# A change to a kernel

A Trainium2 kernel in Tile for eight cores. Each change is traced through the code before it is run; then its result is given, and at the end why.

## The inputs

From the reference program:

~~~python
D_MODEL = 1024
BATCH = 1
SEQ = 1024
DEPTH = 1
GRID_W = 64
CTX_LEN = 256
N_MOD = 6
D_MIX = D_MODEL
D_REC = D_MIX // 2
REC_HEADS = 8
REC_HEAD_DIM = D_REC // REC_HEADS
CONV_W = 4
LRU_C = 8.0
D_POOL = D_MIX // 4
POOL_WINDOWS = (2, 4, 8, 16)
POOL_GROUP = D_POOL // len(POOL_WINDOWS)
D_FOUR = D_MIX - D_REC - D_POOL
FOUR_HEADS = 4
FOUR_HEAD_DIM = D_FOUR // FOUR_HEADS
D_IN = 2 * D_REC + D_POOL + D_FOUR
N_GROUPS = 4
EXPERTS_PER_GROUP = 4
N_EXPERTS = N_GROUPS * EXPERTS_PER_GROUP
TOP_K_EXPERT = 2
D_EXPERT = 512
EPS = 1e-6
kernel_name = 'hybrid_rglru_pool_fourier_hmoe_dit'
~~~

The reference program's inputs, by name, type and shape, before any split over the cores:

~~~text
x: bfloat16 [1, 1024, 1024]
c: bfloat16 [1, 1024]
ctx: bfloat16 [1, 256, 1024]
c_ctx: bfloat16 [1024]
mod_w: bfloat16 [1, 1024, 6144]
mod_b: bfloat16 [1, 6144]
norm_mix_g: bfloat16 [1, 1024]
norm_ffn_g: bfloat16 [1, 1024]
w_in: bfloat16 [1, 1024, 1536]
conv_w: bfloat16 [1, 4, 512]
conv_b: bfloat16 [1, 512]
rec_gate_a_w: bfloat16 [1, 2, 8, 64, 64]
rec_gate_a_b: bfloat16 [1, 2, 512]
rec_gate_x_w: bfloat16 [1, 2, 8, 64, 64]
rec_gate_x_b: bfloat16 [1, 2, 512]
rec_lambda: bfloat16 [1, 2, 512]
pool_w: bfloat16 [1, 4, 64, 64]
pool_scale: bfloat16 [1, 256]
fourier_w: bfloat16 [1, 4, 64, 64]
w_out: bfloat16 [1, 1024, 1024]
router_group_w: bfloat16 [1, 1024, 4]
router_group_b: bfloat16 [1, 4]
router_expert_w: bfloat16 [1, 1024, 16]
router_expert_b: bfloat16 [1, 16]
expert_w_gate: bfloat16 [1, 16, 1024, 512]
expert_w_up: bfloat16 [1, 16, 1024, 512]
expert_w_down: bfloat16 [1, 16, 512, 1024]
final_norm_g: bfloat16 [1024]
~~~

## The kernel

This version passes the check below. Parts that the changes do not touch are left out, as marked.

~~~python
from contextlib import ExitStack
import numpy as np
import concourse.bass as bass
from concourse import mybir
from concourse.replica_groups import PhysicalAddress, get_dma_mask_from_physical, logical_to_physical_core_id
ALL = ("core_a", "core_b", "hbm")
GRP = ("core_a", "core_b")
CAP = 64
def input_shard_spec():
    return {
        "x": (None, ALL, None),
        "ctx": (None, ALL, None),
        "c": (None, ALL),
        "c_ctx": (ALL,),
        "mod_w": (None, ALL, None),
        "conv_w": (None, None, ALL),
        "conv_b": (None, ALL),
        "rec_gate_a_w": (None, None, ALL, None, None),
        "rec_gate_a_b": (None, None, ALL),
        "rec_gate_x_w": (None, None, ALL, None, None),
        "rec_gate_x_b": (None, None, ALL),
        "rec_lambda": (None, None, ALL),
# ... lines 23 to 26 left out
def _tables():
    p = np.arange(128)[:, None]
    k = np.arange(1024)[None, :]
    th = 2 * np.pi * ((k * p) % 1024) / 1024
    cosm = np.cos(th).reshape(128, 128, 8).transpose(0, 2, 1)
    sinm = np.sin(th).reshape(128, 128, 8).transpose(0, 2, 1)
    trig = np.stack([cosm, sinm], axis=1)
    thi = trig.astype(np.float16)
    trig = np.stack([thi, (trig - thi).astype(np.float16)], axis=1)
    d = np.arange(64)
    ph = 2 * np.pi * ((d[:, None] * d[None, :]) % 64) / 64
# ... lines 38 to 44 left out
    for g, w in enumerate((2, 4, 8, 16)):
        def band(n):
            t = np.arange(n)
            lo = np.clip(t - w // 2, 0, n)
            hi = np.clip(t + (w - w // 2), 0, n)
            return ((t[:, None] >= lo[None, :]) & (t[:, None] < hi[None, :])).astype(np.float32), hi - lo
        rb, rc = band(16)
        cb, ccn = band(64)
        cnt = (rc[:, None] * ccn[None, :]).reshape(1024).astype(np.float32)
        bm[g] = np.einsum("ab,cd->acbd", rb, cb).reshape(1024, 1024) - np.diag(cnt)
        ic[g] = 1.0 / cnt
    return trig, dq, bm, ic
def kernel(tc, ins, outs):
    nc = tc.nc
    BF, F32, F16, I32 = mybir.dt.bfloat16, mybir.dt.float32, mybir.dt.float16, mybir.dt.int32
    A, OP, AX = mybir.ActivationFunctionType, mybir.AluOpType, mybir.AxisListType
# ... lines 61 to 70 left out
    t_iota = nc.inline_tensor(
        np.tile(np.arange(CAP, dtype=np.float32), (128, 16)).astype(bfnp), name="t_iota")
# ... lines 73 to 75 left out
    V, S, P = nc.vector, nc.scalar, nc.gpsimd
    def act(out, in_, func=A.Copy, **kw):
        return S.activation(out=out, in_=in_, func=func, **kw)
    def exchange(out, in_, **kw):
        with tc.collective(replica_groups=G8, shared_outs=[out], sems=1) as cc:
            (r,) = cc.sems
            inc = cc.remote_dma_broadcast_einops(out, in_, remote_sem=r, **kw)
            cc.wait_inc(r, inc, acquire=[out])
        return cc
    def after(inst, *deps):
        for d in deps:
            if d is not None:
                tc.add_manual_dep(inst.ins, d.ins.name, mybir.DependencyInfo(
                    mybir.DependencyClass.Sync, mybir.DependencyReason.DATA), reason="order")
        return inst
    def order(inst, *deps):
        for d in deps:
            if d is not None:
                tc.add_manual_dep(inst.ins, d.ins.name, mybir.DependencyInfo(
                    mybir.DependencyClass.NoSync, mybir.DependencyReason.DATA), reason="order")
        return inst
    perm = tc.sbuf_pool(name="perm", bufs=1)
    psum = tc.psum_pool(name="ps", bufs=8)
    with perm as pp, psum as ps:
        def bank(shape=(128, 512), dt=F32, name="bk"):
            return ps.tile(list(shape), dt, name=name, tag="bk")
        def warm(n):
            pw_ = bank()
            for _ in range(n):
                mm(pw_[:], lhsT=wo[:, 0, 0:128], rhs=wo[:, 0, 0:512], start=True, stop=True)
        def rowvec(vi, dep=None, mm_dep=None):
            pv = [bank() for _ in range(2)]
            for k in range(8):
                order(mm(pv[k // 4][:, (k % 4) * 128:(k % 4 + 1) * 128], lhsT=m2h[:, vi, k:k + 1].broadcast_to([128, 128]),
                         rhs=idb[:], start=True, stop=True), mm_dep)
            for n in range(2):
                after(act(bcv[vi][:, n * 512:(n + 1) * 512], pv[n][:]), dep)
        idf = pp.tile([128, 128], F32, name="idf")
        idb = pp.tile([128, 128], BF, name="idb")
        onesf = pp.tile([128, 128], F32, name="onesf")
        onesb = pp.tile([128, 128], F16, name="onesb")
        m2h = pp.tile([128, 5, 8], F16, name="m2h")
        mhalf = pp.tile([128, 16], F32, name="mhalf")
        vec = pp.tile([128, 128], F32, name="vec")
        wo = pp.tile([128, 8, 1024], BF, name="wo")
        wrf = pp.tile([128, 8, 20], F32, name="wrf")
        rbias = pp.tile([128, 20], F32, name="rbias")
        bcg = pp.tile([128, 1024], BF, name="bcg")
        bcr = pp.tile([128, 2, 1024], BF, name="bcr")
        bcv = {1: bcr[:, 0], 2: bcr[:, 1], 3: bcg[:]}
        fgb = pp.tile([128, 1024], BF, name="fgb")
        xh = pp.tile([128, 1024], BF, name="xh")
        yrecv = pp.tile([128, 8, 2, 128], F16, name="yrecv")
        xl = [pp.tile([128, 4, 160], BF, name="xl%d" % h) for h in range(2)]
        g1c = pp.tile([128, 8], F32, name="g1c")
        tri = pp.tile([128, 128], BF, name="tri")
        iota = pp.tile([128, 16, CAP], BF, name="iota")
        with tc.sbuf_pool(name="stA", bufs=1) as pa, ExitStack() as stack:
            mw = pp.tile([128, 6144], BF, name="mw", tag="t3")
            stg = pa.tile([64, 128], BF, name="stg")
            stb = pa.tile([32, 128], BF, name="stb")
            ch = pa.tile([32, 1024], BF, name="ch")
            cT = pa.tile([128, 2], BF, name="cT")
# ... lines 139 to 147 left out
            nc.sync.dma_start(out=cT[:, 0:1], in_=ins["c"].rearrange("o p -> p o"))
            nc.scalar.dma_start(out=cT[:, 1:2], in_=ins["c_ctx"][:].unsqueeze(1))
            nc.sync.dma_start(out=mw[:, 0:1024], in_=ins["mod_w"][0, :, 0:1024])
            nc.scalar.dma_start(out=mw[:, 1024:2048], in_=ins["mod_w"][0, :, 1024:2048])
# ... lines 152 to 158 left out
            wi = pa.tile([128, 8, 128], BF, name="wi")
            wi2 = pa.tile([128, 8, 128], BF, name="wi2")
# ... lines 161 to 165 left out
            gab = pa.tile([128, 64], BF, name="gab")
            gxb = pa.tile([128, 64], BF, name="gxb")
            nc.sync.dma_start(out=gab[:], in_=ins["rec_gate_a_w"].rearrange("o d h i j -> (o d h i) j"))
            nc.sync.dma_start(out=gxb[:], in_=ins["rec_gate_x_w"].rearrange("o d h i j -> (o d h i) j"))
            pwf = pa.tile([128, 64], BF, name="pwf")
            nc.sync.dma_start(out=pwf[0:64, 0:32], in_=ins["fourier_w"][0, 0])
            nc.sync.dma_start(out=pwf[64:128, 0:32], in_=ins["pool_w"][0, 0])
            xTt = pp.tile([128, 2, 8, 4, 160], BF, name="xTt", tag="t1")
            xTa = [xTt[:, h] for h in range(2)]
            rcv1 = pa.tile([128, 8, 16, 2], F32, name="rcv1")
            rcv2 = pa.tile([128, 8, 32, 1], F32, name="rcv2")
            rbc = pa.tile([128, 8, 160], F32, name="rbc")
# ... lines 178 to 180 left out
            def xchg(out, in_, **kw):
                r = slots.pop(0)
                inc = cc.remote_dma_broadcast_einops(out, in_, remote_sem=r, **kw)
                trig = cc.last_trigger
                cc.wait_inc(r, inc, acquire=[out])
                return trig
            V.memset(onesf[:], 1.0)
            V.memset(onesb[:], 1.0)
            P.memset(mhalf[:], -0.5)
            c32 = pa.tile([128, 2], F32, name="c32")
            sc = pa.tile([128, 8], F32, name="sc")
# ... lines 192 to 194 left out
            cs = pa.tile([128, 2, 2], F16, name="cs")
            V.tensor_scalar(out=cs[:, :, 0], in0=sc[:, 2:4], scalar1=0.5, scalar2=None, op0=OP.mult)
            V.scalar_tensor_tensor(out=cs[:, :, 1], in0=sc[:, 2:4], scalar=0.5, in1=cs[:, :, 0], op0=OP.mult, op1=OP.subtract)
            def mod_part(rcv, ct0, nct, ncv, name):
                pm = bank((128, nct, ncv, 2), F32)
                for ct in range(nct):
                    mm(pm[:, ct], lhsT=mw[:, (ct0 + ct) * 128:(ct0 + ct + 1) * 128], rhs=cs[:, 0:ncv], start=True, stop=True)
                snd = pa.tile([128, nct, ncv], F32, name=name + "s", tag="snd")
                V.tensor_reduce(out=snd[:], in_=pm[:], axis=AX.X, op=OP.add)
                return xchg(rcv[:], snd[:], repeat="R p a c -> S p R a c")
            def mod_sum(rcv, ct0, nct, ncv, name):
                res = pa.tile([128, nct, ncv], F32, name=name)
                V.tensor_reduce(out=res[:], in_=rcv[:].rearrange("p r a c -> p a c r"), axis=AX.X, op=OP.add)
                V.tensor_tensor(out=res[:], in0=res[:],
                                in1=vec[:, ct0:ct0 + nct].unsqueeze(2).broadcast_to([128, nct, ncv]), op=OP.add)
                return res
            mod_part(rcv1, 0, 16, 2, "mod1")
            for h in range(2):
# ... lines 213 to 222 left out
            ss = pa.tile([128, 8], F32, name="ss")
            junk = pa.tile([128, 1024], BF, name="junk", tag="jk")
# ... lines 225 to 229 left out
            rdg = pa.tile([128, 160], F32, name="rdg", tag="rw")
# ... lines 231 to 235 left out
            rls = pa.tile([128, 160], F32, name="rls")
# ... lines 237 to 239 left out
            def bulk(out, in_, small=False):
                d = after(nc.sync.dma_start(out=out, in_=in_), chain[-2])
                if not small:
                    chain.append(d)
                return d
            bulk(mw[:, 2048:4096], ins["mod_w"][0, :, 2048:4096])
            bulk(mw[:, 4096:6144], ins["mod_w"][0, :, 4096:6144])
            dqt = pa.tile([64, 8, 2, 64], F32, name="dqt", tag="dq")
            bulk(dqt[:], t_dq[:, :])
            trg = pa.tile([128, 2, 2, 8, 128], F16, name="trg")
            bulk(trg[:, 0], t_trig[:, 0:2048])
            bulk(trg[:, 1], t_trig[:, 2048:4096])
            gli = pa.tile([128, 1024], F32, name="gli")
            gel, icb = gli[0:64, :], gli
            bulk(icb[64:96, :], t_ic[bass.ds(grp, 1), :].partition_broadcast(32), small=True)
            bmt = pa.tile([128, 8, 1024], BF, name="bmt", tag="t2")
# ... lines 256 to 260 left out
            wr = pa.tile([128, 8, 20], BF, name="wr")
            bulk(wr[:, :, 0:4], ins["router_group_w"][0].rearrange("(k p) e -> p k e", p=128), small=True)
            bulk(wr[:, :, 4:20], ins["router_expert_w"][0].rearrange("(k p) e -> p k e", p=128), small=True)
            rb = pa.tile([128, 20], BF, name="rb")
            bulk(rb[:, 0:4], ins["router_group_b"][0:1, :].partition_broadcast(128), small=True)
            bulk(rb[:, 4:20], ins["router_expert_b"][0:1, :].partition_broadcast(128), small=True)
            bulk(tri[:], t_tri[:, :], small=True)
            bulk(iota[:].rearrange("p a b -> p (a b)"), t_iota[:, :])
            bulk(fgb[:], ins["final_norm_g"][:].unsqueeze(0).partition_broadcast(128))
            wu = pp.tile([128, 2, 8, 512], BF, name="wu")
            for e in range(2):
# ... lines 272 to 279 left out
            for _ in range(10):
                order(mm(pw_[:], lhsT=idb[:], rhs=xh[:, 0:512], start=True, stop=True), t_mm)
            V.tensor_copy(out=vec[:, 64:96], in_=tpb[:])
            lam = vec[:, 73:74]
            sv = pa.tile([128, 16], F32, name="sv")
            V.tensor_scalar(out=sv[:, 0:1], in0=lam, scalar1=-1.0, scalar2=0.0, op0=OP.mult, op1=OP.max)
            V.scalar_tensor_tensor(out=sv[:, 1:2], in0=lam, scalar=-1.0, in1=lam, op0=OP.mult, op1=OP.min)
            act(sv[:, 2:3], sv[:, 1:2], A.Exp)
            V.tensor_scalar(out=sv[:, 3:4], in0=sv[:, 2:3], scalar1=1.0, scalar2=None, op0=OP.add)
            act(sv[:, 4:5], sv[:, 3:4], A.Ln)
            V.tensor_scalar(out=sv[:, 5:6], in0=sv[:, 3:4], scalar1=-1.0, scalar2=1e-30, op0=OP.add, op1=OP.max)
            V.reciprocal(out=sv[:, 6:7], in_=sv[:, 5:6])
            V.tensor_tensor(out=sv[:, 7:8], in0=sv[:, 4:5], in1=sv[:, 6:7], op=OP.mult)
# ... lines 293 to 301 left out
            gs = pa.tile([128, 8, 2], F32, name="gs")
            V.scalar_tensor_tensor(out=gs[:], in0=mod1[:, 8:16], scalar=1.0,
                                   in1=vec[:, 48:56].unsqueeze(2).broadcast_to([128, 8, 2]), op0=OP.add, op1=OP.mult)
            whl = pa.tile([128, 2, 8, 128], F16, name="whl", tag="a1")
            whl2 = pa.tile([128, 2, 8, 128], F16, name="whl2", tag="a2")
            whc = pa.tile([128, 2, 8, 64], F16, name="whc", tag="a3")
# ... lines 308 to 312 left out
            sh = pa.tile([128, 8, 2, 2], F16, name="sh")
# ... lines 314 to 318 left out
            def zmm(pz, mt, n, ks):
                for k in ks:
                    for h in range(2):
                        mm(pz[:], lhsT=(whl, whl2)[mt][:, h, k], rhs=xTa[k // 4][:, n * 4:n * 4 + 4, k % 4, 32:160],
                           start=(k == 0 and h == 0), stop=(k == 7 and h == 1))
            def zc(half):
                for k in range(half * 4, half * 4 + 4):
                    for h in range(2):
                        mm(pzc[:], lhsT=whc[:, h, k], rhs=xTa[half][:, :, k % 4, 0:32], start=(k == 0 and h == 0), stop=(k == 7 and h == 1))
            for half in range(2):
                zc(half)
# ... lines 330 to 335 left out
            zb = pa.tile([128, 2, 2], F32, name="zb")
            V.tensor_reduce(out=zb[:], in_=pb[:].rearrange("p m h c -> p m c h"), axis=AX.X, op=OP.add)
            mod_part(rcv2, 16, 32, 1, "mod2")
            wd = pp.tile([128, 2, 4, 1024], BF, name="wd", tag="t3")
# ... lines 340 to 342 left out
            pw32 = pa.tile([128, 32], F32, name="pw32")
            after(V.tensor_copy(out=pw32[:], in_=pwf[:, 0:32]), gs_i)
            Gr = pa.tile([128, 57, 64], F16, name="Gr")
            Gl = pa.tile([64, 57, 64], F16, name="Gl")
# ... lines 347 to 351 left out
            Gf = pa.tile([64, 32], F32, name="Gf")
# ... lines 353 to 360 left out
            wab = pa.tile([128, 2, 128], F32, name="wab")
# ... lines 362 to 365 left out
            nb = pa.tile([128, 2], F32, name="nb")
            zb2 = pa.tile([128, 2], F32, name="zb2")
# ... lines 368 to 370 left out
            zxc = pa.tile([64, 259], F32, name="zxc")
            zx = pa.tile([128, 515], F32, name="zx")
            V.tensor_copy(out=zxc[:, 0:2], in_=nb[0:64, 1:2].broadcast_to([64, 2]))
            V.tensor_copy(out=zxc[:, 258:259], in_=nb[0:64, 1:2])
            V.tensor_copy(out=zx[0:64, 0:2], in_=nb[0:64, 0:1].broadcast_to([64, 2]))
            V.tensor_copy(out=zx[64:128, 514:515], in_=nb[64:128, 0:1])
            cb = pa.tile([128, 4], F32, name="cb")
            V.tensor_reduce(out=cb[:, 0:1], in_=vec[:, 66:70], axis=AX.X, op=OP.add)
            for j in range(2):
                V.scalar_tensor_tensor(out=cb[:, 1 + j:2 + j], in0=zb2[:, j:j + 1], scalar=cb[:, 0:1],
                                       in1=vec[:, 70:71], op0=OP.mult, op1=OP.add)
            u = pa.tile([128, 1280], F32, name="u")
            u2 = pa.tile([128, 512], F32, name="u2", tag="jk")
            def r4(ap):
                return ap.rearrange("p (r t) -> p r t", t=128)
            def conv(eng, dst, src, p0, n, bcol):
                np_ = slice(0, p0)
                eng.tensor_scalar(out=dst, in0=src[:, 0:n], scalar1=vec[np_, 66:67],
                                  scalar2=cb[np_, bcol:bcol + 1], op0=OP.mult, op1=OP.add)
                for t in range(1, 4):
                    eng.scalar_tensor_tensor(out=dst, in0=src[:, t:t + n], scalar=vec[np_, 66 + t:67 + t],
                                             in1=dst, op0=OP.mult, op1=OP.add)
            V.tensor_tensor(out=zxc[:, 2:258].rearrange("p (r t) -> p r t", t=32), in0=pzc[:], in1=rbc[0:64, :, 0:32], op=OP.mult)
# ... lines 394 to 404 left out
            zg = pa.tile([128, 1024], F32, name="zg")
# ... lines 406 to 408 left out
            CH = ((0, 256), (256, 512), (768, 512))
            thr = pa.tile([128, 1280], F32, name="thr", tag="a1")
            thx = pa.tile([128, 1280], F32, name="thx")
            av = pa.tile([128, 1280], F32, name="av", tag="a3")
            hs = thr
            for o, n in CH:
                sl = slice(o, o + n)
                pga, pgx = bank(), bank()
                mm(pga[:, 0:n], lhsT=wab[:, 0], rhs=u[:, sl], start=True, stop=True)
# ... lines 418 to 425 left out
            zpf = pa.tile([128, 1024], F32, name="zpf")
# ... lines 427 to 431 left out
            for o, n in CH:
                sl = slice(o, o + n)
                s_i = after(act(thr[:, sl], thr[:, sl], A.Sqrt), t_i, x_i)
                V.tensor_tensor(out=thx[:, sl], in0=thx[:, sl], in1=thr[:, sl], op=OP.mult)
                scan_i = V.tensor_tensor_scan(out=hs[:, sl], data0=av[:, sl], data1=thx[:, sl],
                                     initial=(hs[:, o - 1:o] if o else 0.0), op0=OP.mult, op1=OP.add)
            uw = pa.tile([128, 8, 2, 32], F16, name="uw")
            order(act(uw[:, :, 0], puw[:]), s_i)
            V.tensor_tensor(out=uw[:, :, 1], in0=puw[:], in1=uw[:, :, 0], op=OP.subtract)
            gel_i = after(act(gel, zg[64:128, :], A.Gelu_apprx_tanh, bias=zb[64:128, 0, 0:1]), s_i)
            ysend = pa.tile([128, 8, 2, 128], F16, name="ysend")
            yf32 = pa.tile([128, 1024], F32, name="yf32")
            zst = pa.tile([128, 1024], F16, name="zst")
            for n in range(2):
                sl = slice(n * 512, (n + 1) * 512)
                P.tensor_copy(out=zst[0:64, sl], in_=zpf[0:64, sl])
                (P, V)[n].tensor_tensor(out=zst[64:128, sl], in0=zpf[0:64, sl], in1=zst[0:64, sl], op=OP.subtract)
# ... lines 449 to 453 left out
            Tsb = pa.tile([128, 2, 8, 2, 32], F16, name="Tsb")
            pTv = pT[:]
            tsb_i = act(Tsb[:, 0].rearrange("p r c j -> p r (c j)"), pTv)
            order(V.tensor_tensor(out=Tsb[:, 1].rearrange("p r c j -> p r (c j)"), in0=pTv, in1=Tsb[:, 0].rearrange("p r c j -> p r (c j)"), op=OP.subtract), scan_i)
            hbT = zg[0:64, :]
            for n in (1, 0):
                sl = slice(n * 512, (n + 1) * 512)
                order(act(hbT[:, sl], hs[64:128, 768 - n * 512:1280 - n * 512][:, ::-1]), tsb_i)
                V.tensor_tensor(out=hbT[:, sl], in0=hbT[:, sl], in1=hs[0:64, 256 + n * 512:768 + n * 512], op=OP.add)
                V.scalar_tensor_tensor(out=yf32[0:64, sl], in0=hbT[:, sl], scalar=0.5, in1=gel[:, sl], op0=OP.mult, op1=OP.mult)
# ... lines 464 to 466 left out
            for n in range(2):
                sl = slice(n * 512, (n + 1) * 512)
                pp_ = bank()
                for j in range(8):
# ... lines 471 to 476 left out
            zbs = pa.tile([64, 1], F32, name="zbs")
            V.tensor_scalar(out=zbs[:], in0=zb[0:64, 1, 0:1], scalar1=1024.0, scalar2=None, op0=OP.mult)
            for hf in range(2):
                pf = bank((128, 4, 128), F32)
                for r_ in range(4):
                    r = hf * 4 + r_
                    terms = [(c, a, b) for c in range(2) for a, b in ((0, 0), (0, 1), (1, 0))]
                    for i, (c, a, b) in enumerate(terms):
                        f_mm = mm(pf[96:128, r_], lhsT=Tsb[:, a, r, c], rhs=trg[:, b, c, r], start=(i == 0), stop=(i == 5))
                        if r == 0 and i == 0:
                            mm(pf[96:128, 0, 0:1], lhsT=Gf[:], rhs=zbs[:], start=False, stop=False)
                pv_ = pf[96:128].rearrange("p r (s t) -> p r s t", t=16)
                ys = [ysend[96:128, :, h].rearrange("p s (t r) -> p r s t", r=8)[:, hf * 4:hf * 4 + 4] for h in range(2)]
                order(act(ys[0], pv_, A.Copy, scale=1.0 / 256), rh_i, ph_i[hf])
                for r_ in range(4):
                    y_last = V.scalar_tensor_tensor(out=ys[1][:, r_], in0=pv_[:, r_], scalar=1.0 / 256, in1=ys[0][:, r_], op0=OP.mult, op1=OP.subtract)
            y_tr = xchg(yrecv[:], ysend[:], rearrange="R p S h t -> S p R h t")
            mod2 = mod_sum(rcv2, 16, 32, 1, "mod2")
            gs2 = pa.tile([128, 8], F32, name="gs2")
# ... lines 496 to 499 left out
            P.tensor_tensor(out=m2h[:, 0], in0=mod2[:, 8:16, 0], in1=m2h[:, 1], op=OP.subtract)
            P.tensor_tensor(out=wrf[:], in0=wr[:], in1=gs2[:].unsqueeze(2).broadcast_to([128, 8, 20]), op=OP.mult)
            for vi in (2, 1, 3):
                rowvec(vi, y_last, f_mm)
            prb = bank((128, 20), F32)
            for k in range(8):
                for i in (1, 0):
                    mm(prb[:], lhsT=m2h[:, i, k:k + 1].broadcast_to([128, 128]), rhs=wr[:, k], start=(k == 0 and i == 1), stop=(k == 7 and i == 0))
            after(V.tensor_tensor(out=rbias[:], in0=prb[:], in1=rb[:], op=OP.add), y_last)
            warm(3)
            wg = pp.tile([128, 2, 8, 512], BF, name="wg", tag="t1")
# ... lines 511 to 513 left out
            for e in range(2):
                for q in range(2):
                    if e == 0 and q == 0:
                        chain[-2:] = [y_tr, y_tr]
                    bulk(wd[:, e, q * 2:q * 2 + 2], ins["expert_w_down"][0, bass.ds(pid + 8 * e, 1), q * 256:(q + 1) * 256].rearrange("o (k p) h -> p (o k) h", p=128))
        with tc.sbuf_pool(name="stB", bufs=1) as pb_:
            hr = [[pb_.tile([128, 8, 4, CAP], BF, name="hr%d%d" % (j, h)) for h in range(2)] for j in range(2)]
            def pieces(name):
                t = [[pb_.tile([128, 2, 1024], BF, name="%s%d%d" % (name, j, h)) if (j, h) != (1, 0) else
                      [pb_.tile([128, 1024], BF, name="%s1m%d" % (name, m)) for m in range(2)] for h in range(2)] for j in range(2)]
                return t
            def piece(t, j, m):
                return t[1][0][m][:] if j == 1 and m < 2 else t[j][m // 2][:, m % 2]
            yb = pieces("yb")
            crv = pb_.tile([128, 8, 4], F32, name="crv")
            x2T = pb_.tile([128, 8, 128], F32, name="x2T")
            sqT = pb_.tile([128, 8, 128], BF, name="sqT")
            st_ = pb_.tile([128, 32], F32, name="st")
            x2 = pb_.tile([128, 1024], F32, name="x2")
            x3 = pb_.tile([128, 1024], F32, name="x3")
            hbf = pb_.tile([128, 1024], BF, name="hbf")
            th = pb_.tile([128, 1024], F32, name="th")
            sqf = pb_.tile([128, 512], F32, name="sqf")
            plg = bank((128, 32), F32)
            pt = [bank() for _ in range(2)]
            def mix(d):
                pm = bank((128, 2, 128), F32)
                for r in range(8):
                    mm(pm[:], lhsT=wo[:, r, d * 128:(d + 1) * 128], rhs=yrecv[:, r], start=(r == 0), stop=(r == 7))
                V.scalar_tensor_tensor(out=x2T[:, d], in0=pm[:, 0], scalar=g1c[:, d:d + 1], in1=xl[d // 4][:, d % 4, 32:160], op0=OP.mult, op1=OP.add)
                V.scalar_tensor_tensor(out=x2T[:, d], in0=pm[:, 1], scalar=g1c[:, d:d + 1], in1=x2T[:, d], op0=OP.mult, op1=OP.add)
                act(sqT[:, d], x2T[:, d], A.Square)
            def project(d):
                i = mm(plg[:, 0:20], lhsT=x2T[:, d], rhs=wrf[:, d], start=(d == 0), stop=(d == 7))
                mm(pss[:], lhsT=sqT[:, d], rhs=oneb[:], start=(d == 0), stop=(d == 7))
                nc.tensor.transpose(pt[d // 4][:, (d % 4) * 128:(d % 4 + 1) * 128], x2T[:, d], idf[:])
                if d % 4 == 3:
                    sl = slice(d // 4 * 512, d // 4 * 512 + 512)
                    act(x2[:, sl], pt[d // 4][:])
                    if d < 4:
                        V.tensor_tensor(out=th[:, sl], in0=pt[d // 4][:], in1=bcv[2][:, sl], op=OP.mult)
            seen = pb_.tile([1, 1], F32, name="seen")
            oneb = pb_.tile([128, 1], BF, name="oneb")
            P.memset(oneb[:], 1.0)
            pss = bank((128, 1), F32)
            for d in range(8):
                mix(d)
                if d >= 2:
                    project(d - 2)
            project(6)
            project(7)
            warm(14)
            V.tensor_scalar(out=st_[:, 2:3], in0=pss[:], scalar1=1.0 / 1024, scalar2=1e-6, op0=OP.mult, op1=OP.add)
            P.tensor_tensor(out=st_[:, 3:4], in0=st_[:, 2:3], in1=mhalf[:, 0:1], op=OP.pow)
            r2 = st_[:, 3:4]
            sl = slice(512, 1024)
            P.tensor_tensor(out=th[:, sl], in0=x2[:, sl], in1=bcv[2][:, sl], op=OP.mult)
            P.tensor_scalar(out=th[:, sl], in0=th[:, sl], scalar1=r2, scalar2=None, op0=OP.mult)
            P.tensor_tensor(out=hbf[:, sl], in0=th[:, sl], in1=bcv[1][:, sl], op=OP.add)
            lg = pb_.tile([128, 20], F32, name="lg")
            V.scalar_tensor_tensor(out=lg[:], in0=plg[:, 0:20], scalar=r2, in1=rbias[:], op0=OP.mult, op1=OP.add)
            V.tensor_reduce(out=st_[:, 4:5], in_=lg[:, 0:4], axis=AX.X, op=OP.max)
            pen = pb_.tile([128, 4], F32, name="pen")
            V.tensor_scalar(out=pen[:], in0=lg[:, 0:4], scalar1=st_[:, 4:5], scalar2=None, op0=OP.is_lt)
            le = pb_.tile([128, 16], F32, name="le")
            V.scalar_tensor_tensor(out=le[:].rearrange("p (g e) -> p g e", g=4),
                                   in0=pen[:].unsqueeze(2).broadcast_to([128, 4, 4]), scalar=-1e30,
                                   in1=lg[:, 4:20].rearrange("p (g e) -> p g e", g=4), op0=OP.mult, op1=OP.add)
            m8 = pb_.tile([128, 8], F32, name="m8")
            V.max(out=m8[:], in_=le[:])
            sel = pb_.tile([128, 16], BF, name="sel")
            V.tensor_scalar(out=sel[:], in0=le[:], scalar1=m8[:, 1:2], scalar2=None, op0=OP.is_ge)
            prk = bank((128, 2, 16), F32)
            mm(prk[:, 0], lhsT=tri[:], rhs=sel[:], start=True, stop=True)
            mm(prk[:, 1], lhsT=onesb[:], rhs=sel[:], start=True, stop=True)
            warm(4)
            cpk = pb_.tile([128, 8, 4], F32, name="cpk")
            P.memset(cpk[:], 0.0)
            V.tensor_copy(out=cpk[:, :, 0:2], in_=prk[:, 1].rearrange("p (j s) -> p s j", j=2))
            V.tensor_reduce(out=st_[:, 5:6], in_=prk[:, 1], axis=AX.X, op=OP.max)
            V.tensor_copy(out=cpk[:, :, 2:3], in_=st_[:, 5:6].unsqueeze(1).broadcast_to([128, 8, 1]))
            rk = pb_.tile([128, 16], BF, name="rk")
            msel = pb_.tile([128, 16], F32, name="msel")
            msel_i = V.tensor_scalar(out=msel[:], in0=sel[:], scalar1=-1024.0, scalar2=1024.0, op0=OP.mult, op1=OP.add)
            order(V.scalar_tensor_tensor(out=hbf[:, 0:512], in0=th[:, 0:512], scalar=r2, in1=bcv[1][:, 0:512], op0=OP.mult, op1=OP.add), msel_i)
            V.tensor_tensor(out=rk[:], in0=prk[:, 0], in1=msel[:], op=OP.add)
            Sm = pb_.tile([128, 16, CAP], BF, name="Sm")
            SG = pb_.tile([128, 2, 4, 8, 16], BF, name="SG")
            SGt = pb_.tile([128, 8, 128], BF, name="SGt")
            gt2 = pb_.tile([128, 16], F32, name="gt2")
            def onehot(j):
                V.tensor_tensor(out=Sm[:, j * 8:j * 8 + 8], in0=iota[:, j * 8:j * 8 + 8],
                                in1=rk[:, j * 8:j * 8 + 8].unsqueeze(2).broadcast_to([128, 8, CAP]), op=OP.is_equal)
            for j in range(2):
                onehot(j)
            eg = pb_.tile([128, 4], F32, name="eg")
            gt1 = pb_.tile([128, 16], F32, name="gt1")
            def gate_values(dep):
                order(V.tensor_scalar(out=st_[:, 6:7], in0=st_[:, 4:5], scalar1=-1.0, scalar2=None, op0=OP.mult), dep)
                act(eg[:], lg[:, 0:4], A.Exp, bias=st_[:, 6:7], accum_out=st_[:, 7:8])
                V.reciprocal(out=st_[:, 8:9], in_=st_[:, 7:8])
                order(V.tensor_tensor(out=st_[:, 9:10], in0=m8[:, 0:1], in1=m8[:, 1:2], op=OP.subtract), dep)
                act(st_[:, 10:11], st_[:, 9:10], A.Tanh, scale=0.5)
                V.tensor_scalar(out=st_[:, 11:12], in0=st_[:, 10:11], scalar1=st_[:, 8:9], scalar2=None, op0=OP.mult)
                V.scalar_tensor_tensor(out=st_[:, 12:13], in0=st_[:, 11:12], scalar=-1.0, in1=st_[:, 8:9], op0=OP.mult, op1=OP.add)
                V.tensor_scalar(out=st_[:, 13:14], in0=st_[:, 12:13], scalar1=0.5, scalar2=None, op0=OP.mult)
                V.tensor_scalar(out=gt1[:], in0=le[:], scalar1=m8[:, 0:1], scalar2=st_[:, 11:12], op0=OP.is_ge, op1=OP.mult)
                V.scalar_tensor_tensor(out=gt2[:], in0=sel[:], scalar=st_[:, 13:14], in1=gt1[:], op0=OP.mult, op1=OP.add)
            hdt = pb_.tile([128, 2, 2, 8, 4, CAP], BF, name="hdt")
            yl = pieces("yl")
            ci = pb_.tile([1, 16], I32, name="ci")
            PE = mybir.EngineType.PE
            def dispatch(j, send, dep=None):
                for d in range(8):
                    ph = bank((128, 8, CAP), F32)
                    mm(ph[:], lhsT=hbf[:, d * 128:(d + 1) * 128], rhs=Sm[:, j * 8:j * 8 + 8], start=True, stop=True)
                    if d % 2 == 0:
                        last = order(V.tensor_copy(out=hdt[:, j, d // 4, :, d % 4], in_=ph[:]), dep)
                    else:
                        act(hdt[:, j, d // 4, :, d % 4], ph[:])
                    if d % 4 == 3:
                        send(hr[j][d // 4][:], hdt[:, j, d // 4], "R p S k f -> S p R k f")
                return last
            def weights_t(dep=None):
                for j in range(2):
                    sg_i = P.tensor_tensor(out=SG[:, j].rearrange("p m r s -> p r m s"),
                                    in0=Sm[:, j * 8:j * 8 + 8, :].rearrange("p r (m s) -> p r m s", s=16),
                                    in1=gt2[:, j * 8:j * 8 + 8].unsqueeze(2).unsqueeze(3).broadcast_to([128, 8, 4, 16]), op=OP.mult)
                    order(sg_i, dep)
                ptg = bank((128, 8, 128), BF)
                for j in range(2):
                    for m in range(4):
                        nc.tensor.transpose(ptg[:, j * 4 + m], SG[:, j, m].rearrange("p r s -> p (r s)"), idb[:])
                return act(SGt[:], ptg[:])
            def sized():
                cr = pb_.tile([1, 4], F32, name="cr")
                V.tensor_reduce(out=cr[:], in_=crv[0:1].rearrange("p r c -> p c r"), axis=AX.X, op=OP.max)
                cw = pb_.tile([1, 16], F32, name="cw")
                V.memset(cw[:], 0.0)
                V.tensor_scalar(out=cw[:, 0:2], in0=cr[:, 0:2], scalar1=1.0, scalar2=float(CAP), op0=OP.max, op1=OP.min)
                for m in range(1, 4):
                    V.tensor_scalar(out=cw[:, 2 * m:2 * m + 2], in0=cr[:, 0:2], scalar1=float(16 * m), scalar2=511.0, op0=OP.is_gt, op1=OP.mult)
                V.tensor_scalar(out=cw[:, 2:8], in0=cw[:, 2:8], scalar1=1.0, scalar2=None, op0=OP.add)
                V.tensor_copy(out=cw[:, 8:9], in_=cr[:, 2:3])
                return V.tensor_copy(out=ci[:], in_=cw[:])
            WHY = "clamped on the vector engine to its range"
            def reg(col, lo, hi, dep=None):
                ld, (v,) = nc.values_load_multi_w_load_instructions(
                    ci[0:1, col:col + 1], engines=[PE], min_val=lo, max_val=hi, skip_runtime_bounds_check_because=WHY)
                for l in ld if dep is not None else ():
                    tc.add_manual_dep(l.ins, dep.ins.name, mybir.DependencyInfo(
                        mybir.DependencyClass.NoSync, mybir.DependencyReason.DATA), reason="order")
                return v
            def size_gate(j, dep=None):
                n = reg(j, 1, CAP, dep)
                ra, rb_ = nc.tensor.shape_register(8 * j), nc.tensor.shape_register(8 * j + 1)
                return ra, rb_, nc.tensor.move_shape([ra, rb_], [[(1, n), (4 * CAP, 8), (1, 1), (1, 1)], [(1, n), (CAP, 8), (1, 1), (1, 1)]])
            def size_down(j, dep):
                ws = [reg(2 * m + j, 1, 512, dep) for m in range(1, 4)]
                rw = [nc.tensor.shape_register(8 * j + 2 + m) for m in range(3)]
                return rw, nc.tensor.move_shape(rw, [[(1, w), (1, 1), (1, 1), (1, 1)] for w in ws])
            def expert(j, dyn, send):
                regs = None
                hid = pb_.tile([128, 4, 4, 8, 16], BF, name="hid", bufs=2)
                for t in range(4):
                    if dyn:
                        for eng, cl in ((V, slice(0, 512)), (P, slice(512, 1024))):
                            order(eng.tensor_tensor(out=wd[:, j, t, cl], in0=wd[:, j, t, cl], in1=bcv[3][:, cl], op=OP.mult), d_i if eng is V else hr_tr)
                    if dyn and t == 0:
                        ra, rb_, i0 = size_gate(j, dyn[0])
                        regs = [rb_, ra, i0]
                    pgt = bank((128, 8, CAP), F32)
                    put = bank((128, 8, CAP), F32)
                    for w, dst in ((wg, pgt), (wu, put)):
                        for k in range(8):
                            o_, r_ = dst[:], hr[j][k // 4][:, :, k % 4]
                            if regs is not None and k > 0:
                                i = mm(o_.shape_from_register(regs[0]), lhsT=w[:, j, k, t * 128:(t + 1) * 128],
                                       rhs=r_.shape_from_register(regs[1]), start=False, stop=(k == 7))
                                after(i, regs[2])
                            else:
                                i = mm(o_, lhsT=w[:, j, k, t * 128:(t + 1) * 128], rhs=r_, start=(k == 0), stop=(k == 7))
                    if dyn and t == 1:
                        rw, i1 = size_down(j, i)
                    sg = pb_.tile([128, 8, CAP], F32, name="sg", bufs=2)
# ... lines 699 to 703 left out
                for m in (2, 3, 0, 1):
                    for n in range(2):
                        py = bank()
                        for t in range(4):
                            o_, r_ = py[:], wd[:, j, t, n * 512:(n + 1) * 512]
                            if regs is not None and m > 0 and t > 0:
                                i = mm(o_.shape_from_register(rw[m - 1]), lhsT=hid[:, t, m].rearrange("p r s -> p (r s)"),
                                       rhs=r_.shape_from_register(rw[m - 1]), start=False, stop=(t == 3))
# ... lines 712 to 716 left out
                        else:
                            act(piece(yl, j, m)[:, 512:1024], py[:])
                    if m == 3 or (m == 1 and j == 0):
                        send(yb[j][m // 2][:], yl[j][m // 2][:], "R (S p) m f -> S (R p) m f")
                    elif j == 1 and m < 2:
                        send(piece(yb, j, m), piece(yl, j, m), "R (S p) f -> S (R p) f")
            xr = pb_.tile([128, 2, 1024], BF, name="xr")
            def residual(eng, prev, dep=None):
                for n in range(2):
                    sl = slice(n * 512, (n + 1) * 512)
                    order(eng.tensor_copy(out=xr[:, 0, sl], in_=prev[:, sl]), dep)
                    eng.tensor_tensor(out=xr[:, 1, sl], in0=prev[:, sl], in1=xr[:, 0, sl], op=OP.subtract)
            def combine():
                pc = [bank() for _ in range(2)]
                for n in range(2):
                    for i in range(2):
                        mm(pc[n][:], lhsT=idb[:], rhs=xr[:, i, n * 512:n * 512 + 512], start=(i == 0), stop=False)
                for j in range(2):
                    for ms in ((2, 3), (0,), (1,)):
                        for n in range(2):
                            for m in ms:
                                mm(pc[n][:], lhsT=SGt[:, j * 4 + m], rhs=piece(yb, j, m)[:, n * 512:n * 512 + 512], start=False, stop=(j == 1 and m == 1))
                return pc
            def again(out, in_, pat):
                exchange(out, in_, rearrange=pat)
            ob = pb_.tile([128, 1024], BF, name="ob")
# ... lines 743 to 755 left out
                            for q in range(1, 8):
                                cc.wait_inc(cc.sems[q - 1], bin(get_dma_mask_from_physical(phys[q], phys[0])).count("1"), acquire=[og[:, q]])
                                nc.sync.dma_start(out=outs[0][0, q * 128:(q + 1) * 128, :], in_=og[:, q])
                    cc.wait_inc(cc.sems[7], met.remote_sem_inc(), acquire=[seen[:]])
            def finish(pc, direct=False):
                for n in range(2):
                    sl = slice(n * 512, (n + 1) * 512)
                    act(sqf[:], pc[n][:], A.Square, accum_out=st_[:, 20 + n:21 + n])
                    if n == 0:
                        V.tensor_scalar(out=st_[:, 22:23], in0=st_[:, 20:21], scalar1=1.0 / 1024, scalar2=1e-6, op0=OP.mult, op1=OP.add)
                        t_i = None
                    else:
                        t_i = V.scalar_tensor_tensor(out=st_[:, 24:25], in0=st_[:, 21:22], scalar=1.0 / 1024, in1=st_[:, 22:23], op0=OP.mult, op1=OP.add)
                    after(V.tensor_tensor(out=th[:, sl], in0=pc[n][:], in1=fgb[:, sl], op=OP.mult), t_i)
                P.tensor_tensor(out=st_[:, 23:24], in0=st_[:, 24:25], in1=mhalf[:, 0:1], op=OP.pow)
                act(ob[:, 0:512], th[:, 0:512], A.Copy, scale=st_[:, 23:24])
                V.tensor_scalar(out=ob[:, 512:1024], in0=th[:, 512:1024], scalar1=st_[:, 23:24], scalar2=None, op0=OP.mult)
                if direct:
                    gather()
                    return
                exchange(og[:], ob[:], repeat="R p f -> S p R f")
                nc.sync.dma_start(out=outs[0][0].rearrange("(r p) f -> p r f", p=128), in_=og[:])
            with tc.collective(replica_groups=G8, shared_outs=[crv[:]] + [hr[j][h][:] for j in range(2) for h in range(2)] + [yb[0][0][:], yb[0][1][:], yb[1][1][:], yb[1][0][0][:], yb[1][0][1][:]], sems=10) as cb_:
                sm = list(cb_.sems)
                def xb(out, in_, pat):
                    r = sm.pop(0)
                    inc = cb_.remote_dma_broadcast_einops(out, in_, remote_sem=r, rearrange=pat)
                    cb_.wait_inc(r, inc, acquire=[out])
                xb(crv[:], cpk[:], "R p S f -> S p R f")
                dispatch(0, xb)
                ci_i = sized()
                d_i = dispatch(1, xb, ci_i)
                hr_tr = cb_.last_trigger
                gate_values(d_i)
                dyn = [None]
                for j in range(2):
                    expert(j, dyn, xb)
                    if j == 0:
                        weights_t(hr_tr)
                        residual(P, x2, hr_tr)
            pc1 = combine()
            finish(pc1, True)
            over = nc.values_load(ci[0:1, 8:9], min_val=0, max_val=128)
            with tc.If(over > CAP):
                act(x3[:, 0:512], pc1[0][:])
                V.tensor_copy(out=x3[:, 512:1024], in_=pc1[1][:])
                V.tensor_scalar(out=rk[:], in0=rk[:], scalar1=float(-CAP), scalar2=None, op0=OP.add)
                for j in range(2):
                    onehot(j)
                    dispatch(j, again)
                weights_t()
                for j in range(2):
                    expert(j, None, again)
                residual(V, x3)
                finish(combine())
~~~

## The check

Each version is built for the chip and then run in the instruction-level simulator with its race detector on. The run must end, and the outputs must be finite and agree with the reference within bounds. A version can fail by a data race, a semaphore race, a deadlock, NaN or inf, wrong values, a read of memory that it has not written, or a refusal by the build. The simulator fills memory that was never written with NaN and refuses most reads of bytes that still belong to an earlier tile. Tile gives a tile its slot at its first write; tiles of one tag take their slots in the order in which the code first writes them, while other ready work may be reordered; a deadlock over slots is found when the kernel is built. The race detector takes semaphore waits and drains, with what follows from them, as order. Queue order serves between TensorE's matmuls and transposes, except in the row-tile case below; on another engine it does not order a compute instruction's write after an earlier compute instruction's read, whatever the distance. It also counts as data races, when nothing orders them, two engines on one PSUM bank and 32-partition quadrant, reads included; two matmuls from different row tiles of one tiling mode into one bank and quadrant; and two Pool instructions in which different Q7 cores both read or both write the same 16 partitions, the cores being counted from each operand's start partition. A wait on an engine's compute instruction covers its earlier compute instructions. Most reads of SBUF or PSUM bytes last written under another tensor's name are refused, padding included.

## Change 1, to the kernel above

~~~diff
--- before.py
+++ after.py
@@ -569,10 +569,15 @@
             sl = slice(512, 1024)
             P.tensor_tensor(out=th[:, sl], in0=x2[:, sl], in1=bcv[2][:, sl], op=OP.mult)
             P.tensor_scalar(out=th[:, sl], in0=th[:, sl], scalar1=r2, scalar2=None, op0=OP.mult)
-            P.tensor_tensor(out=hbf[:, sl], in0=th[:, sl], in1=bcv[1][:, sl], op=OP.add)
+            h_i = P.tensor_tensor(out=hbf[:, sl], in0=th[:, sl], in1=bcv[1][:, sl], op=OP.add)
+            def piece_h(q, dep):
+                sl = slice(q * 128, q * 128 + 128)
+                order(V.scalar_tensor_tensor(out=hbf[:, sl], in0=th[:, sl], scalar=r2, in1=bcv[1][:, sl], op0=OP.mult, op1=OP.add), dep)
             lg = pb_.tile([128, 20], F32, name="lg")
-            V.scalar_tensor_tensor(out=lg[:], in0=plg[:, 0:20], scalar=r2, in1=rbias[:], op0=OP.mult, op1=OP.add)
-            V.tensor_reduce(out=st_[:, 4:5], in_=lg[:, 0:4], axis=AX.X, op=OP.max)
+            r_i = V.scalar_tensor_tensor(out=lg[:], in0=plg[:, 0:20], scalar=r2, in1=rbias[:], op0=OP.mult, op1=OP.add)
+            piece_h(0, r_i)
+            r_i = V.tensor_reduce(out=st_[:, 4:5], in_=lg[:, 0:4], axis=AX.X, op=OP.max)
+            piece_h(1, r_i)
             pen = pb_.tile([128, 4], F32, name="pen")
             V.tensor_scalar(out=pen[:], in0=lg[:, 0:4], scalar1=st_[:, 4:5], scalar2=None, op0=OP.is_lt)
             le = pb_.tile([128, 16], F32, name="le")
@@ -580,7 +585,8 @@
                                    in0=pen[:].unsqueeze(2).broadcast_to([128, 4, 4]), scalar=-1e30,
                                    in1=lg[:, 4:20].rearrange("p (g e) -> p g e", g=4), op0=OP.mult, op1=OP.add)
             m8 = pb_.tile([128, 8], F32, name="m8")
-            V.max(out=m8[:], in_=le[:])
+            r_i = V.max(out=m8[:], in_=le[:])
+            piece_h(2, r_i)
             sel = pb_.tile([128, 16], BF, name="sel")
             V.tensor_scalar(out=sel[:], in0=le[:], scalar1=m8[:, 1:2], scalar2=None, op0=OP.is_ge)
             prk = bank((128, 2, 16), F32)
@@ -589,23 +595,24 @@
             warm(4)
             cpk = pb_.tile([128, 8, 4], F32, name="cpk")
             P.memset(cpk[:], 0.0)
-            V.tensor_copy(out=cpk[:, :, 0:2], in_=prk[:, 1].rearrange("p (j s) -> p s j", j=2))
-            V.tensor_reduce(out=st_[:, 5:6], in_=prk[:, 1], axis=AX.X, op=OP.max)
-            V.tensor_copy(out=cpk[:, :, 2:3], in_=st_[:, 5:6].unsqueeze(1).broadcast_to([128, 8, 1]))
             rk = pb_.tile([128, 16], BF, name="rk")
             msel = pb_.tile([128, 16], F32, name="msel")
             msel_i = V.tensor_scalar(out=msel[:], in0=sel[:], scalar1=-1024.0, scalar2=1024.0, op0=OP.mult, op1=OP.add)
-            order(V.scalar_tensor_tensor(out=hbf[:, 0:512], in0=th[:, 0:512], scalar=r2, in1=bcv[1][:, 0:512], op0=OP.mult, op1=OP.add), msel_i)
+            piece_h(3, msel_i)
             V.tensor_tensor(out=rk[:], in0=prk[:, 0], in1=msel[:], op=OP.add)
             Sm = pb_.tile([128, 16, CAP], BF, name="Sm")
             SG = pb_.tile([128, 2, 4, 8, 16], BF, name="SG")
             SGt = pb_.tile([128, 8, 128], BF, name="SGt")
             gt2 = pb_.tile([128, 16], F32, name="gt2")
-            def onehot(j):
-                V.tensor_tensor(out=Sm[:, j * 8:j * 8 + 8], in0=iota[:, j * 8:j * 8 + 8],
+            def onehot(j, eng=V, dep=None):
+                i = eng.tensor_tensor(out=Sm[:, j * 8:j * 8 + 8], in0=iota[:, j * 8:j * 8 + 8],
                                 in1=rk[:, j * 8:j * 8 + 8].unsqueeze(2).broadcast_to([128, 8, CAP]), op=OP.is_equal)
-            for j in range(2):
-                onehot(j)
+                return order(i, dep)
+            oh_i = onehot(0)
+            order(V.tensor_copy(out=cpk[:, :, 0:2], in_=prk[:, 1].rearrange("p (j s) -> p s j", j=2)), oh_i)
+            V.tensor_reduce(out=st_[:, 5:6], in_=prk[:, 1], axis=AX.X, op=OP.max)
+            V.tensor_copy(out=cpk[:, :, 2:3], in_=st_[:, 5:6].unsqueeze(1).broadcast_to([128, 8, 1]))
+            onehot(1, P, h_i)
             eg = pb_.tile([128, 4], F32, name="eg")
             gt1 = pb_.tile([128, 16], F32, name="gt1")
             def gate_values(dep):
~~~

### Trace

1. The hunks, in order.
   - Hunk 1: `h_i` names the Pool add into `hbf[:, 512:1024]`. `piece_h(q, dep)` writes `hbf` columns 128q to 128q+127 on VectorE. Pieces 0 and 1 follow `lg` and the `st_[:, 4:5]` maximum.
   - Hunk 2: `r_i` names `V.max`; piece 2 follows it.
   - Hunk 3: the three `cpk` instructions move below `onehot(0)`. Piece 3 replaces the 512-wide `hbf` write. `onehot` takes an engine and a dependency, and `onehot(1, P, h_i)` writes `Sm[:, 8:16]` on GpSimd.
   - No tile, pool tag, shape or semaphore is added.

2. Does the split cover the old write? q = 0 gives 0:128, q = 1 gives 128:256, q = 2 gives 256:384 and q = 3 gives 384:512. Together they are exactly `hbf[:, 0:512]`, each column once, with the same operands: `th`, scalar `r2`, `bcv[1]`. The inner `sl` is a local of `piece_h`, so the outer `slice(512, 1024)` is not disturbed; the three Pool instructions that use the outer one come before the definition anyway. Coverage is complete.

3. Are the inputs of the early pieces written? `th[:, 0:512]` comes from `project(3)`: `V.tensor_tensor(out=th[:, sl], in0=pt[d // 4][:], in1=bcv[2][:, sl], op=OP.mult)`, under `if d < 4`. All eight `project` calls are above. `r2` is `st_[:, 3:4]`, written by the Pool `pow`, also above. `bcv[1]` is a half of `bcr`, filled by `rowvec(1, ...)`. Each is a traced tile access, so the pieces get real waits on the Pool `pow` and on the copies. The VectorE pipeline does not make a same-engine read after write safe, as the Trainium skill's VectorE page warns; here the tile history supplies the waits, and `order` is not relied on for data.

4. Can the NoSync edges form a cycle? Piece 0 follows `lg`, piece 1 the maximum, piece 2 `V.max`, and piece 3 `msel_i`. No producer of those four reads `hbf`: the chain is `plg` → `lg` → `st_` → `pen` → `le` → `m8` → `sel` → `msel`. The copy into `cpk` follows `oh_i`, and `onehot(0)` needs `iota` and `rk`; `rk` needs `prk[:, 0]` and `msel`. None of these needs `cpk`. `onehot(1)` follows `h_i`, whose inputs are `th` and `bcv[1]`. Every edge points to an earlier instruction on the same engine. There is no cycle.

5. Is the function change sound in Python? `eng=V` binds an existing name; `order(i, dep)` loops over deps, skips `None` and returns `inst`. So `oh_i = onehot(0)` is an instruction usable by `order(..., oh_i)`. In the overflow branch `onehot(j)` takes the defaults and stays on VectorE for both j. `order` reads `inst.ins` and `d.ins.name`, and `h_i`, like every `r_i`, is an engine builder's return value. The printed closures do not refer to `r_i` or `h_i`.

6. Is the Pool compare legal? `iota[:, 8:16]` is [128, 8, 64] BF in SBUF; `rk[:, 8:16].unsqueeze(2).broadcast_to([128, 8, CAP])` is the same shape with step 0; the output is `Sm[:, 8:16]`, BF in SBUF. No operand is in PSUM, which GpSimd could not touch. All have 128 partitions from partition 0 and three dimensions. `weights_t` already gives Pool a `tensor_tensor` with a step-0 broadcast and a BF output. The skill gives elementwise `tensor_tensor` on GpSimd an fp32 path; it does not list which compare operators are allowed there. No printed line forbids `is_equal`, so a small build risk stays.

7. Are the compare values the same? `iota` holds 0 to 63, exact in BF. `rk` is the same BF tile. A selected token has msel = -1024 + 1024 = 0; an unselected one has 1024 added, far above 63 even after BF rounding. Equality on Pool therefore gives the same 0 or 1. Values do not move.

8. Does anything race on `Sm` or `rk`? VectorE writes `Sm[:, 0:8]`, Pool writes `Sm[:, 8:16]`: disjoint free bytes. `rk` is written once by VectorE, then read by VectorE and Pool; the Pool read is a cross-engine dependency that gets a semaphore. `dispatch(1)` reads `Sm[:, 8:16]` on TensorE and waits for Pool. `weights_t` reads both halves on Pool: each Q7 core reads its own 16 partitions, and every operand starts at partition 0, so no two cores share a partition. In the overflow branch, VectorE rewrites `rk` and `Sm` after Pool's and TensorE's reads, which the history also orders.

9. Is `hbf` still complete for dispatch? `hbf[:, d * 128:(d + 1) * 128]` for d = 0 reads piece 0, for d = 3 piece 3, and for d = 4 to 7 the Pool half. The matmul for d = 3 waits on piece 3. The second use of `th`, in `finish`, overwrites columns 0:512 after the pieces read them; those writes carry dependencies on the pieces, which are older readers.

10. Does moving the `cpk` block break its consumers? Three writes remain: columns 0:2, then `st_[:, 5:6]`, then column 2, on top of `P.memset(cpk[:], 0.0)`, which still precedes them in the code. So all of `cpk` is written before `xb(crv[:], cpk[:], ...)`, and column 3 has the memset's zero. If Pool ran `onehot(1)` before the memset, it would wait for `rk` and `iota`, which need no `cpk`; the queue cannot lock.

11. PSUM: `prk` is one bank, read by VectorE only, in `rk`, the copy and the maximum. It is held until the maximum, now after `onehot(0)`. The next `bk` tiles are the `ph` tiles of `dispatch(0)`, eight of them in eight slots. If one needs `prk`'s slot, it waits for VectorE instructions that depend on `rk` and `onehot(0)`, not on any `ph`. Does `hdt`'s copy on VectorE sit in front of the readers? They come first in code and depend on nothing later, so the slot frees. No other engine reads this bank while VectorE does.

12. Semaphores: the list of `xb` calls and its ten semaphores is unchanged: one for `crv`, four for `hr`, five for `yb`. Sending `cpk` later changes time only; `cb_.wait_inc` still pairs each send with its own semaphore. Parts of `gather` and of `expert` are left out; the diff does not edit them.

13. Weighing: no step found a missing writer, an unordered pair or a cycle. The riskiest new access is Pool's read of `rk` and write of `Sm[:, 8:16]`; `onehot`'s `eng.tensor_tensor(out=Sm[:, j * 8:j * 8 + 8], ...)` is a traced tile access with SBUF operands from partition 0, which closes it. What remains is a refusal of `is_equal` on Pool, not supported by any printed line. The forecast is that the version passes.

Verdict before the run: it passes the check (chance of passing: 87 in 100).

### Result

The version was refused by the build.

~~~text
AssertionError: tensor_tensor on nc.gpsimd: is_equal with in0 dt.bfloat16, in1 dt.bfloat16 and out dt.bfloat16 has no Pool-engine datapath: with a floating-point out the Pool engine runs only pow, or add, subtract and mult on floating-point inputs (neuron-cc: NCC_IBIR766 "the Pool engine only supports pow/add/subtract/mult for float TensorTensor", or NCC_IXCG966 / NCC_IXCG083 when in0 is a 32- or 64-bit integer); use nc.vector.tensor_tensor
~~~

## Trying a fix

The message refuses a `tensor_tensor` on `nc.gpsimd`: `is_equal` with bfloat16 `in0`, `in1` and output. With a floating-point output, Pool runs only pow, or add, subtract and mult on floating-point inputs. The change's line `onehot(1, P, h_i)` sets it off: it passes `P` as `eng`, so the compare of `iota[:, 8:16]` with `rk[:, 8:16]` into `Sm[:, 8:16]` is built for Pool. Step 6 left this operator as a risk. `onehot(0)` and both overflow calls take the default `V`. A repair can supply an engine that runs this `tensor_tensor` compare, which the message names as `nc.vector`. The call alone is at fault, so the split of `hbf` and the later `cpk` block stay. `h_i` orders Pool's queue and goes from the call too. The other printed Pool `tensor_tensor` calls use add, subtract, mult or pow.

~~~diff
--- before.py
+++ after.py
@@ -613,5 +613,5 @@
             V.tensor_reduce(out=st_[:, 5:6], in_=prk[:, 1], axis=AX.X, op=OP.max)
             V.tensor_copy(out=cpk[:, :, 2:3], in_=st_[:, 5:6].unsqueeze(1).broadcast_to([128, 8, 1]))
-            onehot(1, P, h_i)
+            onehot(1)
             eg = pb_.tile([128, 4], F32, name="eg")
             gt1 = pb_.tile([128, 16], F32, name="gt1")
~~~

The compare returns to VectorE, where the passing kernel built the same operands, so the refusal should go. `Sm[:, 8:16]` still has its writer before `dispatch` and `weights_t`, and no tile, semaphore or PSUM bank is added. The refusal may have hidden a fault in the four `hbf` pieces or in the moved `cpk` reads of `prk`, but tile history orders their data and every `order` edge points backward within VectorE. A pass is very likely. Chance of passing: 93 in 100.

The patched version passed the check.

The run confirms that the build accepts the version once the second compare is on VectorE, and that the `hbf` pieces and the moved `cpk` block pass with it; it was not run on a chip. The patch cures the fault. It gives up the move of the second compare to Pool and leaves `h_i` unused. No hunk was tested alone.

## Why change 1 failed

The rule that decides the case stands in the message: it limits which operators a Pool `tensor_tensor` with a floating-point output may run, and a compare is outside that set. The builder asserts as the instruction is made, so no program results. Before the change `onehot` called `V.tensor_tensor` for both j, which kept the compare off Pool.

The trace in hindsight. Step 6 went wrong. It asked whether the Pool compare is legal, checked memory, partitions and dimensions, and then closed on an absence: "No printed line forbids `is_equal`, so a small build risk stays." Its support was that `weights_t` runs a Pool `tensor_tensor` with a broadcast and BF output, but that call uses `OP.mult`, so it says nothing of a compare.

The printed code offered a hint: every printed Pool `tensor_tensor` of the kernel before the change is an add, subtract, mult or pow, while the compares (`is_lt`, `is_ge`, `is_gt`, `is_equal`) all ran on `V`. That is a reason for doubt, not a proof; the rule itself stands only in the message. Step 13 named the refusal as what remained and still forecast a pass, which was wrong. What it said the traced access with SBUF operands "closes" was the risk of the access itself, and that does not bear on the operator.

Step 4 said that every edge points to an earlier instruction "on the same engine"; for these new edges that holds. Step 7's "Equality on Pool therefore gives the same 0 or 1" falls with step 6, since this compare has no Pool datapath; its figures for `iota` and `msel` are not in question. Step 11 said that the next `bk` tiles after `prk` are the `ph` tiles of `dispatch(0)`; the `pw_` tile of `warm(4)` comes first in the code. It also said that the VectorE readers of `prk` depend on `rk` and `onehot(0)`. The copy into `cpk[:, :, 0:2]` does, through its edge on `oh_i`; the write of `rk` is itself a reader of `prk`. Neither slip has a part in the refusal. Step 8's ordering of Pool's read of `rk` was never run, since the refused version was not built and the patched version makes that read on VectorE.

To carry over. When a change moves a `tensor_tensor` to GpSimd, check its operator against what the Pool engine runs for those dtypes: with a floating-point output only pow, or add, subtract and mult on floating-point inputs, so a bf16 `is_equal` is refused.
